# A change to a kernel

A Trainium2 kernel in raw Bass. Each change is traced through the code before it is run; then its result is given, and at the end why.

## The inputs

From the reference program:

~~~python
D_MODEL = 1024
BATCH = 1
SEQ = 512
DEPTH = 1
DEC_BATCH = 8
DEC_SEQ = 8
PAST_LEN = 4096
PAGE_SIZE = 128
D_MIX = D_MODEL
D_POOL = D_MIX // 2
D_CONV = D_MIX - D_POOL
POOL_WINDOWS = (2, 4, 8, 16)
N_POOL_GROUPS = len(POOL_WINDOWS)
POOL_GROUP = D_POOL // N_POOL_GROUPS
POOL_STATE = max(POOL_WINDOWS) - 1
CONV_HEADS = 8
CONV_HEAD_DIM = D_CONV // CONV_HEADS
CONV_W = 3
D_IN = D_POOL + 3 * D_CONV
N_EXPERT_GROUPS = 4
EXPERTS_PER_GROUP = 8
N_EXPERTS = N_EXPERT_GROUPS * EXPERTS_PER_GROUP
TOP_K_IN_GROUP = 2
D_EXPERT = D_MODEL // 2
DEEPNORM_ALPHA = (2.0 * DEPTH) ** 0.25
DEEPNORM_BETA = (8.0 * DEPTH) ** -0.25
LN_EPS = 1e-5
kernel_name = "hymba_pool_shortconv_hiermoe_step"
_drawn_inputs = setup_inputs
def setup_inputs(seed: int = 0) -> dict:
    key = jax.random.key(seed)
    ks = jax.random.split(key, 20)
    f32 = jnp.float32
    nrm = lambda k, shape, s: jax.random.normal(k, shape, f32) * s
    return {
        "x_prompt": nrm(ks[0], (BATCH, SEQ, D_MODEL), 1.0),
        "x_sample": nrm(ks[1], (DEC_BATCH, DEC_SEQ, D_MODEL), 1.0),
        "state_pool": nrm(ks[2], (DEC_BATCH, POOL_STATE, D_POOL), 1.0),
        "state_conv": nrm(ks[3], (DEC_BATCH, CONV_W - 1, D_CONV), 1.0),
        "w_in": nrm(ks[4], (D_MODEL, D_IN), D_MODEL ** -0.5),
        "w_pool_map": nrm(ks[5], (N_POOL_GROUPS, POOL_GROUP, POOL_GROUP), POOL_GROUP ** -0.5),
        "pool_scale": 1.0 + nrm(ks[6], (D_POOL,), 0.02),
        "conv_w": nrm(ks[7], (CONV_W, D_CONV), CONV_W ** -0.5),
        "w_out": nrm(ks[8], (D_MIX, D_MODEL), D_MIX ** -0.5 * DEEPNORM_BETA),
        "ln1_g": 1.0 + nrm(ks[9], (D_MODEL,), 0.02),
        "ln1_b": nrm(ks[10], (D_MODEL,), 0.02),
        "w_group": nrm(ks[11], (D_MODEL, N_EXPERT_GROUPS), D_MODEL ** -0.5),
        "b_group": nrm(ks[12], (N_EXPERT_GROUPS,), 0.01),
        "w_expert": nrm(ks[13], (D_MODEL, N_EXPERTS), D_MODEL ** -0.5),
        "b_expert": nrm(ks[14], (N_EXPERTS,), 0.01),
        "w1": nrm(ks[15], (N_EXPERTS, D_MODEL, D_EXPERT), D_MODEL ** -0.5),
        "w3": nrm(ks[16], (N_EXPERTS, D_MODEL, D_EXPERT), D_MODEL ** -0.5),
        "w2": nrm(ks[17], (N_EXPERTS, D_EXPERT, D_MODEL), D_EXPERT ** -0.5 * DEEPNORM_BETA),
        "ln2_g": 1.0 + nrm(ks[18], (D_MODEL,), 0.02),
        "ln2_b": nrm(ks[19], (D_MODEL,), 0.02),
    }
def setup_inputs(seed=0):
    import zlib
    import numpy as np
    out = dict(_drawn_inputs(seed))
    spreads = {}
    factors = {'pool_scale': 11.355, 'b_group': 8.0, 'b_expert': 22.51, 'ln2_g': 8.368, 'ln2_b': 8.213}
    for name, (base, spread) in spreads.items():
        noise = np.random.default_rng([zlib.crc32(name.encode()), seed]).standard_normal(out[name].shape)
        drawn = base * np.exp(spread * noise) if base else spread * noise
        out[name] = __import__('jax').numpy.asarray(drawn.astype(out[name].dtype))
    for name, factor in factors.items():
        out[name] = (out[name] * factor).astype(out[name].dtype)
    return out
~~~

## The kernel

This version passes the check below. Parts that the changes do not touch are left out, as marked.

~~~python
from contextlib import ExitStack
import concourse.bass as bass
from concourse import mybir
F32 = mybir.dt.float32
F32R = mybir.dt.float32r
BF16 = mybir.dt.bfloat16
I32 = mybir.dt.int32
ALU = mybir.AluOpType
ACT = mybir.ActivationFunctionType
AX = mybir.AxisListType
P = 128
D = 1024
KD = D // P
SEQ = 512
NB, NS = 8, 8
T = SEQ + NB * NS
HALF = T // 2
NT = 5
ROWS = [P, P, P, P, NB * NS]
# ... lines 20 to 28 left out
EG, EPG = 4, 8
E = EG * EPG
NR = EG + E
F = 512
KF = F // P
SLOTS = 64
XTILES = (2 * T) // SLOTS
TILES = E + XTILES
NQ = (T - 1) // SLOTS
ALPHA = 2.0 ** 0.25
# ... lines 39 to 45 stand in the diff
KH = KD // 2
B1, B3, BY, BHT = 0, 1, 2, 5
BX, BXT = (3, 6), (4, 7)
BASE = 16512
X_AT = BASE
BLOCKS_AT = X_AT + 4 * NT * D
# ... lines 52 to 57 stand in the diff
    ctx = ExitStack()
# ... lines 59 to 66 stand in the diff
        x_low = at("x_low", X_AT, NT, D, dt=F32R)
        blocks = at("blocks", BLOCKS_AT, 9, BLK)
# ... lines 69 to 84 left out
        io_flat = at("io", MIX_AT, 6 * D)[:, :]
        x_high = at("x_high", MIX_AT, NT, D, dt=F32R)
# ... lines 87 to 92 stand in the diff
            for size in shape[1:]:
                n *= size
            small[0] += (n + 31) // 32 * 32
            return nc.alloc_sbuf_tensor_at(name, shape, dt, offset=offset)
# ... lines 97 to 100 left out
        ye_mem = sb("ye", [P, 2, DH])
        ident = sb("ident", [P, P])
        before = sb("before", [P, P], BF16)
        ones = sb("ones", [P, P], BF16)
        iota = sb("iota", [P, SLOTS])
# ... lines 106 to 112 stand in the diff
        stats = sb("stats", [P, 2, 6])
        mv = sb("mv", [P, 2])
        rstd = sb("rstd", [P, NT, 2])
        std = sb("std", [P, 1])
# ... lines 117 to 131 stand in the diff
        b_router = ye_flat[:, DP + KD * NR:DP + KD * NR + NR]
        win_a = blocks[:, 7, :].rearrange("p (k c) -> p k c", k=KD)
# ... lines 134 to 152 left out
        counts = equal_flat[:, 0:HIST]
# ... lines 154 to 160 stand in the diff
                    n *= s
                a = next(a for a in areas if a[0] + n <= a[1])
# ... lines 163 to 170 left out
        take = router_memory()
# ... lines 172 to 175 left out
        past_cnt = take(E, NQ)
# ... lines 177 to 179 left out
        e_hot = take(NT, 2, EPG)
        top = take(4, NT)
# ... lines 182 to 198 stand in the diff
        win_loaded = [sem(f"win_loaded{c}") for c in range(1, 4)]
# ... lines 200 to 217 left out
        wout_is_high, wout_is_low = sem("wout_is_high"), sem("wout_is_low")
# ... lines 219 to 225 stand in the diff
        logits_done, logits_kept = sem("logits_done"), sem("logits_kept")
# ... lines 227 to 238 left out
        h1_done = sem("h1_done")
# ... lines 240 to 253 stand in the diff
                return 3 * i + {"w1": 0, "w3": 1, "w2": 2}[kind]
            return 6 * m + {"w1": 2 * i, "w3": 2 * i + 1, "w2": 4 + i}[kind]
        block = ctx.enter_context(nc.Block())
        def wait(eng, semaphore, value):
            if not (isinstance(value, int) and value == 0):
                eng.wait_ge(semaphore, value)
        turn_banks = [4, 5, 0, 1, 2, 3, 4, 5, 2, 3]
        def token_rows(tensor_prompt, tensor_sample, j):
            if j < NT - 1:
                return tensor_prompt[0, j * P:(j + 1) * P, :]
            return tensor_sample.rearrange("b s d -> (b s) d")
        @block.sync
        def _(sp):
# ... lines 267 to 292 left out
            def load_in(b, w, e):
                src = w[e] if isinstance(e, int) else w[bass.DynSlice(e, 1)].rearrange("e d f -> (e d) f")
                sp.dma_start(in_block(b).rearrange("p (g c) f -> p g c f", g=2),
                             src.rearrange("(g p c) f -> p g c f", g=2, c=KH)).then_inc(block_loaded[b], 16)
            def load_out(b, e):
# ... lines 298 to 303 stand in the diff
            sp.dma_start(win_b, win[:, :, DP:2 * DP]).then_inc(win_loaded[2], 16)
# ... lines 305 to 307 left out
            sp.dma_start(win_b, wout[:, :, 512:D]).then_inc(wout_loaded[1], 16)
# ... lines 309 to 315 left out
            sp.wait_ge(out_done, NT)
            load_in(6, w1, 2)
            load_in(7, w3, 2)
            sp.wait_ge(out_done, 2 * NT)
# ... lines 320 to 336 stand in the diff
                else:
                    load_out(b, 2 * m + i - 4)
            for n in range(RING, 6 * PAIRS):
                load_next(n)
# ... lines 341 to 374 stand in the diff
            pe.wait_ge(consts_made, 1)
            def turn_x(j):
                r = ROWS[j]
                pe.wait_ge(x_loaded[j], 16)
                for h in range(2):
# ... lines 380 to 382 left out
                    for i in range(4):
                        mm = pe.transpose(ps[:, b, i * r:(i + 1) * r], x_view[0:r, j, 4 * h + i, :], ident[0:r, 0:r])
# ... lines 385 to 510 left out
            for i in range(NT):
                for j in range(i + 1):
                    mm = pe.matmul(ps[:, 5, i * E:(i + 1) * E], before[:, :] if j == i else ones[:, :], mask[:, j, :],
                                   start=(j == 0), stop=(j == i))
            mm.then_inc(pos_done, 1)
            for j in range(NT):
                mm = pe.matmul(ps[:, 6, 0:E], ones[:, :], mask[:, j, :], start=(j == 0), stop=(j == NT - 1))
            mm.then_inc(count_done, 1)
            def fetch_first(i, before_last=None):
# ... lines 520 to 525 stand in the diff
                    for g in range(2):
                        mm = pe.matmul(ps[64 * g:64 * g + 64, BX[0], :], hot_first[:, i, j, :],
                                       x_tok[:, j, g * DH:(g + 1) * DH], start=(j == 0), stop=(j == NT - 1))
                mm.then_inc(fetched, 1)
            def turn_first(i):
                pe.wait_ge(xe_kept, i + 1)
                v = xe[:, 0, :].rearrange("p (q c) -> p c q", c=KH)
# ... lines 533 to 540 stand in the diff
                            mm = pe.matmul(ps[:, BX[g], :], hot[:, j, :], x[:, j, g * DH:(g + 1) * DH],
                                           start=(j == 0 and x is x_high), stop=(j == NT - 1 and x is x_low))
                    mm.then_inc(fetched, 1)
                    if in_between and g == 0:
                        in_between()
# ... lines 546 to 552 left out
            def into_hidden(kind, b, loads, seq, i):
                done, bank = (h1_done, B1) if kind == "w1" else (h_done, B3)
                w = in_block(b)
                wait(pe, silu_ready if kind == "w1" else h_ready, seq)
                pe.wait_ge(block_loaded[b], loads)
                for k in range(KD):
                    x = xeT[:, k, i * SLOTS:(i + 1) * SLOTS]
                    for g in range(2):
                        mm = pe.matmul(ps[64 * g:64 * g + 64, bank, 0:FH], x, w[:, k, g * FH:(g + 1) * FH],
                                       start=(k == 0), stop=(k == KD - 1))
                mm.then_inc(done, 1)
            def turn_hidden(seq):
                pe.wait_ge(h_ready, seq + 1)
                wait(pe, hT_ready, seq)
                v = h_rows.rearrange("p (q c) -> p c q", c=2)
                for c in range(2):
                    mm = pe.transpose(ps[:, BHT, c * P:(c + 1) * P], v[:, c, :], ident[:, :])
                mm.then_inc(h_turned, 1)
# ... lines 571 to 582 left out
            def first_pair():
# ... lines 584 to 592 left out
                into_hidden("w1", 3, 16, 1, 1)
# ... lines 594 to 600 stand in the diff
                    n = load_of(kind, i, u)
                    return n % RING, rounds * 16 + 16 * (n // RING + 1)
# ... lines 603 to 607 left out
                turn_hidden(s)
# ... lines 609 to 635 stand in the diff
            n_more = pe.value_load(extra[0:1, XTILES:XTILES + 1], min_val=1, max_val=XTILES)
# ... lines 637 to 643 stand in the diff
        @block.scalar
        def _(act):
            def copy(out, in_, **kw):
                return nc.scalar.activation(out, in_, ACT.Copy, **kw)
# ... lines 648 to 752 left out
            def deviation(n, r, eps_):
                act.wait_ge(var_ready, n + 1)
                nc.scalar.activation(std[0:r, :], mv[0:r, 1:2], ACT.Sqrt, bias=eps_[0:r, :]).then_inc(std_ready, 1)
# ... lines 756 to 758 left out
            for j in range(NT):
# ... lines 760 to 766 stand in the diff
            act.wait_ge(diff_ready, 2)
            nc.scalar.activation(top[:, 3, :], top[:, 2, :], ACT.Exp).then_inc(exp_ready, 1)
            def silu_of(seq):
                wait(act, h_ready, seq)
                act.wait_ge(h1_done, seq + 1)
# ... lines 772 to 775 left out
            def keep_xeT_first(i):
                act.wait_ge(xe_turned, i + 1)
                for h in range(2):
                    last = copy(xeT[:, h * KH:(h + 1) * KH, i * SLOTS:(i + 1) * SLOTS],
                                ps[:, BXT[0], :].rearrange("p (c g s) -> p c g s", c=KH, g=2)[:, :, h, :])
                last.then_inc(xeT_ready, 1)
            def keep_xe(m):
                for g in range(2):
                    act.wait_ge(fetched, 2 * m + g + 1)
                    copy(xe[:, g, :], ps[:, BX[g], :]).then_inc(xe_kept, 1)
            def keep_xeT(m):
                for g in range(2):
# ... lines 788 to 840 stand in the diff
# ... lines 841 to 843 left out
            g.affine_select(out=ident[:, :], in_=ident[:, :], compare_op=ALU.not_equal, fill=1.0, base=0,
                            pattern=[[-1, P]], channel_multiplier=1).then_inc(consts_made, 1)
# ... lines 846 to 849 left out
            g.iota(counts, [[1, HIST]], base=1, channel_multiplier=0,
                   allow_small_or_imprecise_dtypes=True).then_inc(fills_made, 1)
# ... lines 852 to 855 left out
# ... lines 856 to 862 stand in the diff
            g.memset(tokval[64:P, NT - 1:NT], 0.0).then_inc(consts_made, 1)
            pool.wait_ge(consts_made, 2)
            for c in range(NG):
# ... lines 866 to 869 left out
                g.tensor_copy(vtail[:, c, HIST:VTAIL].rearrange("p (b t) -> p b t", b=NB),
                              v[:, PV:VEXT].rearrange("p (b t) -> p b t", b=NB)[:, :, NS:]).then_inc(vtail_kept, 1)
            for c in range(NG):
                pool.wait_ge(in_dve, c + 1)
                v = vext[c % 2]
# ... lines 875 to 911 stand in the diff
            steps = [0]
            deviations = [0]
            def settled(ins):
                steps[0] += 1
                ins.then_inc(step, 1)
                dve.wait_ge(step, steps[0])
# ... lines 918 to 1021 left out
            def deviation_of(row, r):
                v.bn_stats(stats[0:r, 0, :], row[:, 0:512])
                settled(v.bn_stats(stats[0:r, 1, :], row[:, 512:D]))
                settled(v.bn_aggr(mv[0:r, :], stats[0:r, :, :].rearrange("p a b -> p (a b)")))
                dve.sem_inc(var_ready, 1)
            def scale_of(r, scale):
                deviations[0] += 1
                dve.wait_ge(std_ready, deviations[0])
                settled(v.reciprocal(scale, std[0:r, :]))
# ... lines 1031 to 1040 left out
            def keep_logits(j):
                r = ROWS[j]
                dve.wait_ge(logits_done, j + 1)
                v.tensor_tensor(logits[0:r, j, :], ps[0:r, 6 + j % 2, 0:NR], b_router[0:r, :], ALU.add).then_inc(logits_kept, 1)
            for j in range(NT):
                residual(0, j).then_inc(out_kept, 1)
            dve.wait_ge(ln1_loaded, 32)
# ... lines 1048 to 1054 stand in the diff
            keep_logits(1)
# ... lines 1056 to 1112 left out
            def make_hot(m, last=False):
                wait(dve, fetched, 2 * m)
                for i in range(2):
                    match_slots(2 * m + i)
                    if not (last and i):
                        move_rel(2 * m + i)
                    sum_choices(2 * m + i, hot[:, :, i * SLOTS:(i + 1) * SLOTS])
# ... lines 1120 to 1148 left out
            v.tensor_scalar(rel[:, :], rel[:, :], -2.0 * SLOTS, None, ALU.add).then_inc(rel_moved, 1)
            v.tensor_tensor(hot_col, row(iota[:, :], A), col.unsqueeze(2).to_broadcast([P, A, SLOTS]), ALU.is_equal)
            settled(v.tensor_tensor(hot_tile, row(iota[:, 0:TILES], A),
# ... lines 1152 to 1160 stand in the diff
            settled(v.tensor_tensor(over[0:1], upto[0:1].unsqueeze(1).to_broadcast([1, XTILES, E]),
                                    iota[0:1, 0:XTILES].unsqueeze(2).to_broadcast([1, XTILES, E]), ALU.is_le))
            settled(v.tensor_reduce(over_n[0:1], over[0:1], AX.X, ALU.add))
# ... lines 1164 to 1175 stand in the diff
                dve.wait_ge(h_done, seq + 1)
                v.scalar_tensor_tensor(h_rows, silu, slot_gate[:, bass.DynSlice(seq, 1)], ps[:, B3, 0:FH],
                                       ALU.mult, ALU.mult).then_inc(h_ready, 1)
            def keep_hT(seq):
                dve.wait_ge(h_turned, seq + 1)
                v.tensor_copy(hT, ps[:, BHT, 0:2 * P].rearrange("p (c s) -> p c s", c=2)).then_inc(hT_ready, 1)
# ... lines 1182 to 1210 stand in the diff
                    dve.wait_ge(fetched, (i + PAIRS) * 2)
                    dve.wait_ge(rel_moved, i + E)
                    dve.wait_ge(hot_ready, i + (E + 1))
                    v.tensor_tensor(equal[:, :, :], iota[:, :].unsqueeze(1).to_broadcast([P, A, SLOTS]),
                                    rel[:, :].unsqueeze(2).to_broadcast([P, A, SLOTS]), ALU.is_equal).then_inc(matched, 1)
                    dve.wait_ge(matched, i + (E + 2))
                    v.tensor_scalar(rel[:, :], rel[:, :], -float(SLOTS), None, ALU.add).then_inc(rel_moved, 1)
# ... lines 1218 to 1238 stand in the diff
def kernel(**inputs):
# ... lines 1240 to 1253 left out
~~~

## The check

Each version is built for the chip and then run in the instruction-level simulator with its race detector on. The run must end, and the outputs must be finite and agree with the reference within bounds. A version can fail by a data race, a semaphore race, a deadlock, NaN or inf, wrong values, a read of memory that it has not written, or a refusal by the build. The simulator fills memory that was never written with NaN and refuses most reads of bytes that still belong to an earlier tile.

## Change 1, to the kernel above

~~~diff
--- before.py
+++ after.py
@@ -39,7 +39,9 @@
 EPS = 1e-5
 PAIR = 2 * SLOTS
 PAIRS = E // 2
-RING = 9
+RING = 8
+YR, ZR = 4, 4
+FAR = 8192.0
 BLK = KD * F
 FH = F // 2
 DH = D // 2
@@ -52,6 +54,7 @@
 MIX_AT = BLOCKS_AT + 4 * 9 * BLK
 HOT_AT = MIX_AT + 4 * NT * D
 SMALL_AT = HOT_AT + 4 * D
+END_AT = BLOCKS_AT + 4 * 8 * BLK
 def build(nc, x_prompt, x_sample, state_pool, state_conv, w_in, w_pool_map, pool_scale, conv_w, w_out,
           ln1_g, ln1_b, w_group, b_group, w_expert, b_expert, w1, w3, w2, ln2_g, ln2_b,
           y_prompt, y_sample, pool_prompt, conv_prompt, pool_sample, conv_sample):
@@ -59,8 +62,10 @@
     with ctx:
         def sem(name):
             return ctx.enter_context(nc.semaphore(name))
-        sums_dram = nc.dram_tensor("expert_sums", (T + SLOTS, D), F32).ap()
-        half_rows = sums_dram.rearrange("t (g d) -> (t g) d", g=2)
+        first_dram = nc.dram_tensor("first_outputs", (T, D), F32).ap()
+        first_rows = first_dram.rearrange("t (g d) -> (t g) d", g=2)
+        prompt_rows = y_prompt[0].rearrange("t (g d) -> (t g) d", g=2)
+        sample_rows = y_sample.rearrange("b s (g d) -> (b s g) d", g=2)
         def at(name, offset, *shape, dt=F32):
             return nc.alloc_sbuf_tensor_at(name, [P, *shape], dt, offset=offset)
         x_tok = at("x_tok", X_AT, NT, D)
@@ -87,6 +92,11 @@
         hot = at("hot", HOT_AT, NT, PAIR, dt=F32R)
         hot_first = at("hot_first", HOT_AT, 2, NT, SLOTS)
         silu = at("silu", HOT_AT + 4 * NT * PAIR, FH)[:, :]
+        final_row = at("final_row", HOT_AT + 4 * NT * PAIR + 4 * FH, TILES, dt=I32)
+        sample_row = at("sample_row", HOT_AT + 4 * NT * PAIR + 4 * FH + 224, TILES, dt=I32)
+        prev_mem = at("prev", END_AT, ZR, DH)
+        ln2 = at("ln2", END_AT + 4 * ZR * DH, 2, DH)
+        ye_more = at("ye_more", END_AT + 4 * (ZR + 2) * DH, 2, DH)
         small = [SMALL_AT]
         def sb(name, shape, dt=F32):
             offset, n = small[0], {F32: 4, I32: 4, BF16: 2}[dt]
@@ -106,7 +116,7 @@
         rev = sb("rev", [P, EPG])
         edges = sb("edges", [P, NQ])
         tokval = sb("tokval", [P, NT])
-        pad_row = sb("pad_row", [P, 1])
+        row_shift = sb("row_shift", [P, 1])
         half_of = sb("half_of", [P, 1])
         chan = sb("chan", [P, NG, 4])
         logits = sb("logits", [P, NT, NR])
@@ -117,15 +127,17 @@
         eps = sb("eps", [P, 2])
         gates = sb("gates", [P, NT, 2])
         rel = sb("rel", [P, 2 * NT])
-        slot_row = sb("slot_row", [P, TILES], I32)
+        first_row = sb("first_row", [P, TILES], I32)
         slot_gate = sb("slot_gate", [P, TILES])
-        scatter_idx = sb("scatter_idx", [P, 1], I32)
+        slot_first = sb("slot_first", [P, TILES])
         extra = sb("extra", [1, XTILES + 1], I32)
         def in_block(b):
             return blocks[:, b, :].rearrange("p (k f) -> p k f", k=KD)
         def out_block(b):
             return blocks[:, b, :].rearrange("p (k d) -> p k d", k=KF)
-        ye = [ye_mem[:, u, :] for u in range(2)]
+        ye = [ye_mem[:, u, :] for u in range(2)] + [ye_more[:, u, :] for u in range(2)]
+        prev = [prev_mem[:, w, :] for w in range(ZR)]
+        row_idx = [rstd[:, j, :].bitcast(I32) for j in (3, 4)]
         ye_flat = ye_mem[:, :, :].rearrange("p a b -> p (a b)")
         w_map = ye_flat[:, 0:NG * P].rearrange("p (g e) -> p g e", g=NG)
         w_router = ye_flat[:, DP:DP + KD * NR].rearrange("p (k c) -> p k c", k=KD)
@@ -154,7 +166,7 @@
         xe = ln1[:, 0, :].rearrange("p (g d) -> p g d", g=2)
         xeT = ln1[:, 1, :].rearrange("p (k s) -> p k s", k=KD)
         def router_memory():
-            areas = [[2734, NT * D]]
+            areas = [[3216, NT * D]]
             def take(*shape):
                 n = 1
                 for s in shape:
@@ -182,17 +194,12 @@
         best = take(NT)
         lift = take(NT)
         cnt, further, upto, first = take(E), take(E), take(E), take(E)
-        pos, quot, base, expert, tile_no, col = [take(NT * 2) for _ in range(6)]
+        pos, quot, base, expert, tile_no, col, later = [take(NT * 2) for _ in range(7)]
         hot_col = io_flat[:, 0:640].rearrange("p (a c) -> p a c", a=10)
         hot_tile = io_flat[:, 640:640 + 10 * TILES].rearrange("p (a c) -> p a c", a=10)
-        slot_val = io_flat[:, 1140:1140 + 20 * TILES].rearrange("p (a b c) -> p a b c", a=10, b=2)
-        over = io_flat[:, 2140:2140 + XTILES * E].rearrange("p (a e) -> p a e", a=XTILES)
+        slot_val = io_flat[:, 1140:1140 + 30 * TILES].rearrange("p (a b c) -> p a b c", a=10, b=3)
+        over = io_flat[:, 2640:2640 + XTILES * E].rearrange("p (a e) -> p a e", a=XTILES)
         over_n = take(XTILES)
-        SHARED = 2
-        head = blocks[:, 0:3, :].rearrange("p a b -> p (a b)")
-        total = head[:, 0:NT * D].rearrange("p (j d) -> p j d", j=NT)
-        normed = head[:, NT * D:NT * 2 * D].rearrange("p (j d) -> p j d", j=NT)
-        ln2 = head[:, NT * 2 * D:NT * 2 * D + 2 * D].rearrange("p (a d) -> p a d", a=2)
         ps = ctx.enter_context(nc.psum_tensor("ps", [P, 8, 512], F32))
         x_loaded = [sem(f"x_loaded{j}") for j in range(NT)]
         value_loaded = [sem(f"value_loaded{c}") for c in range(NG)]
@@ -219,7 +226,7 @@
         tail_turned, tail_kept = sem("tail_turned"), sem("tail_kept")
         tail_stored = sem("tail_stored")
         out_done, out_kept = sem("out_done"), sem("out_kept")
-        x1_ready, x1_stored = sem("x1_ready"), sem("x1_stored")
+        x1_ready = sem("x1_ready")
         var_ready, std_ready = sem("var_ready"), sem("std_ready")
         x1_turned = sem("x1_turned")
         x1T_ready = sem("x1T_ready")
@@ -240,14 +247,18 @@
         h_done, silu_ready, h_ready = sem("h_done"), sem("silu_ready"), sem("h_ready")
         h_turned, hT_ready = sem("h_turned"), sem("hT_ready")
         y_done, y_kept = sem("y_done"), sem("y_kept")
-        index_ready, issued = sem("index_ready"), sem("issued")
-        scattered = sem("scattered")
+        y_filled = sem("y_filled")
+        first_cleared, first_stored = sem("first_cleared"), sem("first_stored")
+        prev_cleared = sem("prev_cleared")
+        prev_loaded = [sem(f"prev_loaded{w}") for w in range(ZR)]
+        prev_added = sem("prev_added")
+        final_ready = sem("final_ready")
+        final_stored = [sem(f"final_stored{w}") for w in range(ZR)]
         ln2_loaded = sem("ln2_loaded")
-        total_loaded = [sem(f"total_loaded{j}") for j in range(NT)]
-        bias_ready, centred = sem("bias_ready"), sem("centred")
-        gained = sem("gained")
-        dve_out, pool_out = sem("dve_out"), sem("pool_out")
-        out_stored = sem("out_stored")
+        index_ready = sem("index_ready")
+        more_loaded, more_stored = sem("more_loaded"), sem("more_stored")
+        more_step, more_seen = sem("more_step"), sem("more_seen")
+        issued = sem("issued")
         step = sem("step")
         def load_of(kind, i, m):
             if isinstance(m, int) and m == 0:
@@ -298,6 +309,8 @@
                 src = w2[e] if isinstance(e, int) else w2[bass.DynSlice(e, 1)].rearrange("e f d -> (e f) d")
                 sp.dma_start(out_block(b).rearrange("p (g c) d -> p g c d", g=2),
                              src.rearrange("(g p c) d -> p g c d", g=2, c=KF // 2)).then_inc(block_loaded[b], 16)
+            for j in range(NT):
+                sp.dma_start(first_dram[j * P:j * P + ROWS[j], :], token_rows(x_prompt, x_sample, j)).then_inc(first_cleared, 16)
             sp.wait_ge(w_low, 4)
             sp.dma_start(win_a, win[:, :, 3 * DP:4 * DP]).then_inc(win_loaded[1], 16)
             sp.wait_ge(w_low, 8)
@@ -320,17 +333,21 @@
             load_in(0, w1, 0)
             load_in(3, w1, 1)
             load_in(4, w3, 1)
-            load_in(8, w1, 3)
-            def load_next(n):
-                b = n % RING
-                freed = n - RING
-                m, i = freed // 6, freed % 6
+            for g in range(2):
+                half = slice(g * DH, (g + 1) * DH)
+                sp.dma_start(ln2[64 * g:64 * g + 64, 0, :], ln2_g[half].partition_broadcast(SLOTS)).then_inc(ln2_loaded, 16)
+                sp.dma_start(ln2[64 * g:64 * g + 64, 1, :], ln2_b[half].partition_broadcast(SLOTS)).then_inc(ln2_loaded, 16)
+            def block_free(n):
+                m, i = (n - RING) // 6, (n - RING) % 6
                 if m == 0:
                     sp.wait_ge((h1_done, h_done, y_done)[i % 3], i // 3 + 1)
                 elif i < 4:
                     sp.wait_ge((h1_done, h_done)[i % 2], 2 * m + i // 2 + 1)
                 else:
                     sp.wait_ge(y_done, 2 * m + i - 3)
+            def load_next(n):
+                b = n % RING
+                block_free(n)
                 m, i = n // 6, n % 6
                 if i < 4:
                     load_in(b, (w1, w3)[i % 2], 2 * m + i // 2)
@@ -341,34 +358,19 @@
             sp.wait_ge(extra_ready, 1)
             n_more = sp.value_load(extra[0:1, XTILES:XTILES + 1], min_val=1, max_val=XTILES)
             e = sp.value_load(extra[0:1, 0:1], min_val=0, max_val=E - 1)
-            sp.wait_ge(h_done, E - 2)
-            load_in(6, w1, e)
-            sp.wait_ge(y_done, E - 3)
-            load_in(7, w3, e)
-            sp.wait_ge(y_done, E - 2)
-            load_out(8, e)
+            block_free(6 * PAIRS)
+            load_in(0, w1, e)
+            block_free(6 * PAIRS + 1)
+            load_in(1, w3, e)
+            block_free(6 * PAIRS + 2)
+            load_out(2, e)
             with sp.If(n_more > 1):
                 with sp.Fori(1, n_more) as v:
                     sp.wait_ge(y_done, v + E)
                     e = sp.value_load(extra[0:1, bass.DynSlice(v, 1)], min_val=0, max_val=E - 1)
-                    load_in(6, w1, e)
-                    load_in(7, w3, e)
-                    load_out(8, e)
-            sp.wait_ge(h1_done, E)
-            sp.dma_start(ln2[:, 0, :], ln2_g.partition_broadcast(P)).then_inc(ln2_loaded, 16)
-            sp.dma_start(ln2[:, 1, :], ln2_b.partition_broadcast(P)).then_inc(ln2_loaded, 16)
-            sp.wait_ge(y_done, E)
-            sp.wait_ge(scattered, n_more * 16 + 16 * E)
-            for j in range(NT):
-                r = ROWS[j]
-                sp.dma_start(total[0:r, j], sums_dram[j * P:j * P + r]).then_inc(total_loaded[j], 16)
-            for j in (0, 2, 1, 3, 4):
-                if j < SHARED:
-                    sp.wait_ge(pool_out, j + 1)
-                else:
-                    sp.wait_ge(dve_out, j - SHARED + 1)
-                sp.dma_start(token_rows(y_prompt, y_sample, j), normed[0:ROWS[j], j, :]).then_inc(out_stored, 16)
-            sp.wait_ge(out_stored, 16 * NT)
+                    load_in(0, w1, e)
+                    load_in(1, w3, e)
+                    load_out(2, e)
         @block.tensor
         def _(pe):
             x_view = x_tok[:, :, :].rearrange("p j (q k) -> p j k q", k=KD)
@@ -520,6 +522,7 @@
                 pe.wait_ge(hot_ready, i + 1)
                 if i:
                     pe.wait_ge(xe_kept, i)
+                    pe.wait_ge(y_filled, i)
                 for j in range(NT):
                     if before_last and j == NT - 1:
                         before_last()
@@ -533,8 +536,9 @@
                 for c in range(KH):
                     mm = pe.transpose(ps[:, BXT[0], c * P:(c + 1) * P], v[:, c, :], ident[:, :])
                 mm.then_inc(xe_turned, 1)
-            def fetch_pair(m, hot_due, in_between=None):
+            def fetch_pair(m, hot_due, filled, in_between=None):
                 pe.wait_ge(hot_ready, hot_due)
+                pe.wait_ge(y_filled, filled)
                 for g in range(2):
                     for j in range(NT):
                         for x in (x_high, x_low):
@@ -594,7 +598,7 @@
                 into_hidden("w3", 4, 16, 1, 1)
                 pe.wait_ge(x_low_ready, NT)
                 pe.wait_ge(table_ready, 1)
-                fetch_pair(1, 4, lambda: turn_hidden(1))
+                fetch_pair(1, 4, 2, lambda: turn_hidden(1))
                 down(5, 16, 1, lambda: turn_pair(1))
             def pair(m, u, rounds):
                 def where(kind, i):
@@ -609,27 +613,29 @@
                 into_hidden("w3", *where("w3", 1), s + 1, 1)
                 down(*where("w2", 0), s)
                 turn_hidden(s + 1)
-                fetch_pair(m + 1, 2 * m + 4)
+                fetch_pair(m + 1, 2 * m + 4, 2 * m + 2)
                 down(*where("w2", 1), s + 1, lambda: turn_pair(m + 1))
             def extra_tile(v):
                 s = E + v
-                into_hidden("w1", 6, 16 * (v + 11), s, 0)
-                into_hidden("w3", 7, 16 * (v + 11), s, 0)
+                into_hidden("w1", 0, 16 * (v + 13), s, 0)
+                into_hidden("w3", 1, 16 * (v + 13), s, 0)
                 turn_hidden(s)
-                down(8, 16 * (v + 11), s)
+                down(2, 16 * (v + 13), s)
             def token_table():
                 pe.wait_ge(table_rhs_ready, 1)
                 for a in range(2 * NT):
                     for g in range(2):
-                        mm = pe.matmul(ps[64 * g:64 * g + 64, 7, 0:2 * TILES], hot_col[:, a, :],
+                        mm = pe.matmul(ps[64 * g:64 * g + 64, 7, 0:3 * TILES], hot_col[:, a, :],
                                        slot_val[:, a, :, :].rearrange("p b c -> p (b c)"), start=(a == 0),
                                        stop=(a == 2 * NT - 1))
                 mm.then_inc(table_done, 1)
             keep_warm(12)
             first_pair()
-            with pe.Fori(0, PAIRS // 3) as n:
-                for u in (1, 2, 3):
-                    pair(n * 3 + u, u, n * 2)
+            with pe.Fori(0, 3) as n:
+                for u in (1, 2, 3, 4):
+                    pair(n * 4 + u, u, n * 3)
+            for m in (13, 14, 15):
+                pair(m, m, 0)
             pe.wait_ge(xeT_ready, 2 * PAIRS + 2)
             extra_tile(0)
             pe.wait_ge(extra_ready, 1)
@@ -637,7 +643,7 @@
             with pe.If(n_more > 1):
                 with pe.Fori(1, n_more) as v:
                     m = v + PAIRS
-                    fetch_pair(m, v + (2 * PAIRS + 2))
+                    fetch_pair(m, v + (2 * PAIRS + 2), v + E)
                     turn_pair(m)
                     pe.wait_ge(xeT_ready, 2 * m + 2)
                     extra_tile(v)
@@ -760,7 +766,6 @@
                 if j + 1 < NT:
                     deviation(j + 1, ROWS[j + 1], eps[:, 0:1])
                 act.wait_ge(x1_ready, j + 1)
-                act.dma_start(sums_dram[j * P:(j + 1) * P, :], x_tok[:, j, :]).then_inc(x1_stored, 16)
                 keep_x1T(j)
             act.wait_ge(diff_ready, 1)
             nc.scalar.activation(g_exp, g_tmp, ACT.Exp).then_inc(exp_ready, 1)
@@ -788,53 +793,72 @@
                     act.wait_ge(xe_turned, 2 * m + g + 1)
                     copy(xeT[:, g * KH:(g + 1) * KH, :],
                          ps[:, BXT[g], :].rearrange("p (c s) -> p c s", c=KH)).then_inc(xeT_ready, 1)
-            def keep_y(u, seq):
-                wait(act, scattered, (seq - 1) * 16 if not isinstance(seq, int) or seq > 1 else 0)
-                act.wait_ge(y_done, seq + 1)
-                copy(ye[u], ps[:, BY, :]).then_inc(y_kept, 1)
+            def fill_first():
+                copy(ye[0], ps[:, BX[0], :]).then_inc(y_filled, 1)
+            def fill_second():
+                nc.scalar.activation(ye[1], ps[:, BX[0], :], ACT.Identity, scale=slot_first[:, 1:2]).then_inc(y_filled, 1)
+            def fill_y(u, i, t):
+                for g in range(2):
+                    half = slice(64 * g, 64 * g + 64)
+                    last = nc.scalar.activation(ye[u][half, :], ps[64 * i:64 * i + 64, BX[g], :], ACT.Identity,
+                                                scale=slot_first[64 * i:64 * i + 64, bass.DynSlice(t, 1)])
+                last.then_inc(y_filled, 1)
+            def y_free(t):
+                if t >= YR:
+                    act.wait_ge(first_stored, 16 * (t - YR + 1))
+                    wait(act, prev_added, t - YR)
             def high_of_x1(j):
                 copy(x_high[:, j, :], x_tok[:, j, :]).then_inc(x_high_ready, 1)
+            def spread(t):
+                act.wait_ge(var_ready, t + NT)
+                nc.scalar.activation(std[:, :], rstd[:, 1, 1:2], ACT.Sqrt, bias=eps[:, 1:2]).then_inc(std_ready, 1)
+            def fill_pair(m):
+                for i in range(2):
+                    y_free(2 * m + i)
+                    fill_y((2 * m + i) % YR, i, 2 * m + i)
             def pair(m):
                 s = 2 * m
                 silu_of(s)
                 silu_of(s + 1)
-                keep_y(0, s)
+                spread(s - 1)
                 keep_xe(m + 1)
                 keep_xeT(m + 1)
-                keep_y(1, s + 1)
+                if m + 1 < PAIRS:
+                    fill_pair(m + 1)
+                else:
+                    y_free(E)
+                    fill_y(E % YR, 0, E)
+                spread(s)
             keep_xe_first(0)
+            fill_first()
             keep_xeT_first(0)
             silu_of(0)
             act.wait_ge(table_ready, 1)
             for j in range(NT):
                 high_of_x1(j)
             keep_xe_first(1)
+            fill_second()
             keep_xeT_first(1)
-            keep_y(0, 0)
             silu_of(1)
             keep_xe(1)
             keep_xeT(1)
-            keep_y(1, 1)
-            with act.Fori(1, PAIRS) as m:
+            fill_pair(1)
+            for m in range(1, PAIRS):
                 pair(m)
             silu_of(E)
-            keep_y(0, E)
+            spread(E - 1)
+            spread(E)
             act.wait_ge(extra_ready, 1)
             n_more = act.value_load(extra[0:1, XTILES:XTILES + 1], min_val=1, max_val=XTILES)
             with act.If(n_more > 1):
                 with act.Fori(1, n_more) as v:
                     keep_xe(v + PAIRS)
                     keep_xeT(v + PAIRS)
+                    act.wait_ge(first_stored, (v + E) * 16)
+                    act.wait_ge(prev_added, v + (E - 1))
+                    fill_y(1, 0, v + E)
                     silu_of(v + E)
-                    act.wait_ge(scattered, (v + E) * 16)
-                    keep_y(1, v + E)
-            for j in range(NT):
-                r = ROWS[j]
-                deviation(NT + j, r, eps[:, 1:2])
-                if j < SHARED:
-                    act.wait_ge(bias_ready, j + 1)
-                    nc.scalar.activation(normed[0:r, j, :], total[0:r, j, :], ACT.Identity, bias=rstd[0:r, j, 1:2],
-                                         scale=rstd[0:r, j, 0:1]).then_inc(centred, 1)
+                    spread(v + E)
         @block.gpsimd
         def _(pool):
             g = nc.gpsimd
@@ -856,7 +880,6 @@
             g.iota(iota[:, :], [[1, SLOTS]], base=0, channel_multiplier=0, allow_small_or_imprecise_dtypes=True)
             g.iota(rev[:, :], [[-1, EPG]], base=EPG, channel_multiplier=0, allow_small_or_imprecise_dtypes=True)
             g.iota(edges[:, :], [[SLOTS, NQ]], base=SLOTS, channel_multiplier=0, allow_small_or_imprecise_dtypes=True)
-            g.iota(pad_row[:, :], [[0, 1]], base=T + 1, channel_multiplier=1, allow_small_or_imprecise_dtypes=True)
             g.iota(tokval[:, :], [[P, NT]], base=1, channel_multiplier=1,
                    allow_small_or_imprecise_dtypes=True).then_inc(fills_made, 1)
             pool.wait_ge(fills_made, 4)
@@ -875,37 +898,74 @@
                 g.tensor_copy(utail[:, c, 0:CHIST], v[:, PU - CHIST:PU])
                 g.tensor_copy(utail[:, c, CHIST:UTAIL].rearrange("p (b t) -> p b t", b=NB),
                               v[:, PU:UEXT].rearrange("p (b t) -> p b t", b=NB)[:, :, NS:]).then_inc(utail_kept, 1)
-            def add_outputs(u, seq):
-                wait(pool, scattered, seq * 16)
-                g.tensor_copy(scatter_idx[:, :], slot_row[:, bass.DynSlice(seq, 1)]).then_inc(index_ready, 1)
-                pool.wait_ge(index_ready, seq + 1)
-                pool.wait_ge(y_kept, seq + 1)
-                pool.sem_inc(issued, 1)
-                g.indirect_dma_start(out=half_rows[:, :],
-                                     out_offset=bass.IndirectOffsetOnAxis(ap=scatter_idx[:, 0:1], axis=0),
-                                     in_=ye[u], in_offset=None, bounds_check=last_row,
-                                     oob_is_err=True, compute_op=ALU.add).then_inc(scattered, 16)
-            last_row = pool.to_reg(2 * (T + SLOTS) - 1)
+            def rows_at(idx):
+                return bass.IndirectOffsetOnAxis(ap=idx, axis=0)
+            def store_first(u, idx):
+                return g.indirect_dma_start(out=first_rows[:, :], out_offset=rows_at(idx), in_=ye[u], in_offset=None,
+                                            bounds_check=last_row, oob_is_err=False)
+            def load_prev(w, idx):
+                return g.indirect_dma_start(out=prev[w], out_offset=None, in_=first_rows[:, :], in_offset=rows_at(idx),
+                                            bounds_check=last_row, oob_is_err=False)
+            def send_prompt(w, idx):
+                return g.indirect_dma_start(out=prompt_rows[:, :], out_offset=rows_at(idx), in_=prev[w], in_offset=None,
+                                            bounds_check=last_prompt_row, oob_is_err=False)
+            def send_sample(w, idx):
+                return g.indirect_dma_start(out=sample_rows[:, :], out_offset=rows_at(idx), in_=prev[w], in_offset=None,
+                                            bounds_check=last_sample_row, oob_is_err=False)
+            def store(t):
+                pool.wait_ge(y_kept, t + 1)
+                store_first(t % YR, first_row[:, t:t + 1]).then_inc(first_stored, 16)
+            def load(t):
+                w = (t - 1) % ZR
+                pool.wait_ge(first_stored, 16 * t)
+                wait(pool, final_stored[w], 32 * ((t - 1) // ZR))
+                load_prev(w, final_row[:, t:t + 1]).then_inc(prev_loaded[w], 16)
+            def send(t):
+                w = (t - 1) % ZR
+                pool.wait_ge(final_ready, t)
+                send_prompt(w, final_row[:, t:t + 1]).then_inc(final_stored[w], 16)
+                send_sample(w, sample_row[:, t:t + 1]).then_inc(final_stored[w], 16)
+            last_row = pool.to_reg(2 * T - 1)
+            last_prompt_row = pool.to_reg(2 * SEQ - 1)
+            last_sample_row = pool.to_reg(2 * NB * NS - 1)
+            pool.wait_ge(out_done, 2 * NT)
+            g.memset(prev_mem[:, :, :], 0.0).then_inc(prev_cleared, 1)
             pool.wait_ge(table_ready, 1)
-            pool.wait_ge(x1_stored, 16 * NT)
-            for seq in range(2):
-                add_outputs(seq, seq)
-            with pool.Fori(1, PAIRS) as m:
-                for u in range(2):
-                    add_outputs(u, 2 * m + u)
-            add_outputs(0, E)
+            pool.wait_ge(prev_cleared, 1)
+            pool.wait_ge(first_cleared, 16 * NT)
+            store(0)
+            load(1)
+            store(1)
+            load(2)
+            for t in range(2, E):
+                store(t)
+                send(t - 1)
+                load(t + 1)
+            send(E - 1)
+            send(E)
+            store(E)
             pool.wait_ge(extra_ready, 1)
             n_more = pool.value_load(extra[0:1, XTILES:XTILES + 1], min_val=1, max_val=XTILES)
+            for w in range(ZR):
+                pool.wait_ge(final_stored[w], 32 * (E // ZR))
             with pool.If(n_more > 1):
                 with pool.Fori(1, n_more) as v:
-                    add_outputs(1, v + E)
-            pool.wait_ge(ln2_loaded, 32)
-            for j in range(SHARED):
-                row = normed[0:ROWS[j], j, :]
-                pool.wait_ge(centred, j + 1)
-                g.tensor_tensor(row, row, ln2[0:ROWS[j], 0, :], ALU.mult).then_inc(gained, 1)
-                pool.wait_ge(gained, j + 1)
-                g.tensor_tensor(row, row, ln2[0:ROWS[j], 1, :], ALU.add).then_inc(pool_out, 1)
+                    g.tensor_copy(row_idx[0][:, 0:1], first_row[:, bass.DynSlice(v + E, 1)]).then_inc(index_ready, 1)
+                    g.tensor_copy(row_idx[0][:, 1:2], final_row[:, bass.DynSlice(v + E, 1)]).then_inc(index_ready, 1)
+                    g.tensor_copy(row_idx[1][:, 0:1], sample_row[:, bass.DynSlice(v + E, 1)]).then_inc(index_ready, 1)
+                    pool.wait_ge(index_ready, v * 3)
+                    pool.wait_ge(first_stored, (v + E) * 16)
+                    pool.sem_inc(issued, 1)
+                    load_prev(0, row_idx[0][:, 1:2]).then_inc(more_loaded, 16)
+                    pool.wait_ge(y_kept, v + (E + 1))
+                    pool.sem_inc(issued, 1)
+                    store_first(1, row_idx[0][:, 0:1]).then_inc(first_stored, 16)
+                    pool.wait_ge(final_ready, v + E)
+                    pool.sem_inc(issued, 1)
+                    send_prompt(0, row_idx[0][:, 1:2]).then_inc(more_stored, 16)
+                    send_sample(0, row_idx[1][:, 0:1]).then_inc(more_stored, 16)
+                    pool.wait_ge(more_stored, v * 32)
+                    pool.wait_ge(first_stored, (v + (E + 1)) * 16)
         @block.vector
         def _(dve):
             v = nc.vector
@@ -1048,7 +1108,7 @@
             dve.wait_ge(router_loaded, 64)
             dve.wait_ge(consts_made, 2)
             settled(v.tensor_scalar(half_of[:, :], tokval[:, 0:1], float(SLOTS + 1), None, ALU.is_ge))
-            v.scalar_tensor_tensor(pad_row[:, :], half_of[:, :], -float(SLOTS), pad_row[:, :], ALU.mult, ALU.add)
+            v.tensor_scalar(row_shift[:, :], half_of[:, :], -2.0, None, ALU.add)
             for j in range(4):
                 norm1(j)
             keep_logits(0)
@@ -1152,9 +1212,19 @@
                                     tile_no.unsqueeze(2).to_broadcast([P, A, TILES]), ALU.is_equal))
             hot4 = hot_tile.rearrange("p (n k) c -> p n k c", k=2)
             val5 = slot_val.rearrange("p (n k) b c -> p n k b c", k=2)
+            seq_no = tile_no.rearrange("p (n k) -> p n k", k=2)
+            after = later.rearrange("p (n k) -> p n k", k=2)
+            for k in range(2):
+                last = v.tensor_tensor(after[:, :, k], seq_no[:, :, k], seq_no[:, :, 1 - k], ALU.is_gt)
+            settled(last)
+            for k in range(2):
+                last = v.tensor_tensor(after[:, :, k], after[:, :, k], tokval[:, :], ALU.mult)
+            settled(last)
             for k in range(2):
                 v.tensor_tensor(val5[:, :, k, 0, :], hot4[:, :, k, :],
                                 tokval[:, :].unsqueeze(2).to_broadcast([P, NT, TILES]), ALU.mult)
+                v.tensor_tensor(val5[:, :, k, 2, :], hot4[:, :, k, :],
+                                after[:, :, k].unsqueeze(2).to_broadcast([P, NT, TILES]), ALU.mult)
                 last = v.tensor_tensor(val5[:, :, k, 1, :], hot4[:, :, k, :],
                                        gates[:, :, k].unsqueeze(2).to_broadcast([P, NT, TILES]), ALU.mult)
             last.then_inc(table_rhs_ready, 1)
@@ -1164,12 +1234,19 @@
             v.tensor_scalar(extra[0:1, 0:XTILES], over_n[0:1], float(E - 1), None, ALU.min)
             v.tensor_scalar(extra[0:1, XTILES:XTILES + 1], upto[0:1, E - 1:E], 1.0, None, ALU.max).then_inc(extra_ready, 1)
             dve.wait_ge(table_done, 1)
-            token = ps[:, 7, 0:TILES]
-            empty = past_cnt.rearrange("p e q -> p (e q)")[:, 0:TILES]
+            token, again = ps[:, 7, 0:TILES], ps[:, 7, 2 * TILES:3 * TILES]
+            none, line, far = [past_cnt.rearrange("p e q -> p (e q)")[:, i * TILES:(i + 1) * TILES] for i in range(3)]
             v.tensor_copy(slot_gate[:, :], ps[:, 7, TILES:2 * TILES])
-            settled(v.tensor_scalar(empty, token, 0.0, pad_row[:, :], ALU.is_equal, ALU.mult))
-            settled(v.scalar_tensor_tensor(empty, token, -1.0, empty, ALU.add, ALU.add))
-            settled(v.tensor_scalar(slot_row[:, :], empty, 2.0, half_of[:, :], ALU.mult, ALU.add))
+            v.tensor_scalar(slot_first[:, :], again, 0.0, None, ALU.is_equal)
+            v.tensor_copy(line, token)
+            settled(v.tensor_scalar(far, again, 2.0, row_shift[:, :], ALU.mult, ALU.add))
+            settled(v.scalar_tensor_tensor(far, slot_first[:, :], FAR, far, ALU.mult, ALU.add))
+            settled(v.tensor_tensor(none, line, again, ALU.is_equal))
+            v.tensor_copy(final_row[:, :], far)
+            settled(v.tensor_scalar(line, line, 2.0, row_shift[:, :], ALU.mult, ALU.add))
+            settled(v.scalar_tensor_tensor(first_row[:, :], none, FAR, line, ALU.mult, ALU.add))
+            settled(v.tensor_scalar(none, far, float(2 * SEQ), FAR, ALU.is_lt, ALU.mult))
+            settled(v.scalar_tensor_tensor(sample_row[:, :], far, -float(2 * SEQ), none, ALU.add, ALU.add))
             dve.sem_inc(table_ready, 1)
             def products(seq):
                 dve.wait_ge(silu_ready, seq + 1)
@@ -1182,29 +1259,62 @@
             def low_of_x1(j):
                 dve.wait_ge(x_high_ready, j + 1)
                 v.tensor_tensor(x_low[:, j, :], x_tok[:, j, :], x_high[:, j, :], ALU.subtract).then_inc(x_low_ready, 1)
+            def add_y(u, seq):
+                dve.wait_ge(y_filled, seq + 1)
+                dve.wait_ge(y_done, seq + 1)
+                v.tensor_tensor(ye[u], ye[u], ps[:, BY, :], ALU.add).then_inc(y_kept, 1)
+            own, other, both_of, gap = mv[:, :], rstd[:, 0, :], rstd[:, 1, :], rstd[:, 2, :]
+            def finish(t, u, w, in_order):
+                in_order(v.tensor_tensor(prev[w], prev[w], ye[u], ALU.add))
+                dve.sem_inc(prev_added, 1)
+                in_order(v.bn_stats(stats[:, 0, :], prev[w]))
+                in_order(v.bn_aggr(own, stats[:, 0, :]))
+                v.tensor_copy(other[0:64, :], own[64:128, :])
+                in_order(v.tensor_copy(other[64:128, :], own[0:64, :]))
+                v.tensor_tensor(both_of, own, other, ALU.add)
+                in_order(v.tensor_tensor(gap, own, other, ALU.subtract))
+                in_order(v.scalar_tensor_tensor(gap[:, 0:1], gap[:, 0:1], 0.25, gap[:, 0:1], ALU.mult, ALU.mult))
+                v.tensor_scalar(gap[:, 1:2], both_of[:, 0:1], 0.5, None, ALU.mult)
+                in_order(v.scalar_tensor_tensor(both_of[:, 1:2], both_of[:, 1:2], 0.5, gap[:, 0:1], ALU.mult, ALU.add))
+                dve.sem_inc(var_ready, 1)
+                v.scalar_tensor_tensor(prev[w], prev[w], gap[:, 1:2], ln2[:, 0, :], ALU.subtract, ALU.mult)
+                dve.wait_ge(std_ready, t + NT)
+                in_order(v.reciprocal(gap[:, 0:1], std[:, :]))
+                v.scalar_tensor_tensor(prev[w], prev[w], gap[:, 0:1], ln2[:, 1, :], ALU.mult, ALU.add).then_inc(final_ready, 1)
+            def final(t):
+                w = (t - 1) % ZR
+                dve.wait_ge(prev_loaded[w], 16 * ((t - 1) // ZR + 1))
+                if t == 1:
+                    dve.wait_ge(ln2_loaded, 64)
+                finish(t, t % YR, w, settled)
             products(0)
             keep_hT(0)
             make_hot(1)
-            dve.wait_ge(x1_stored, 16 * NT)
+            add_y(0, 0)
             for j in range(NT):
                 low_of_x1(j)
             products(1)
             keep_hT(1)
             make_hot(2)
-            with dve.Fori(1, PAIRS - 2) as m:
-                for i in range(2):
-                    products(2 * m + i)
-                    keep_hT(2 * m + i)
-                make_hot(m + 2)
-            for i in range(2):
-                products(2 * PAIRS - 4 + i)
-                keep_hT(2 * PAIRS - 4 + i)
-            make_hot(PAIRS, True)
-            for i in range(2):
-                products(2 * PAIRS - 2 + i)
-                keep_hT(2 * PAIRS - 2 + i)
+            add_y(1, 1)
+            for m in range(1, PAIRS):
+                products(2 * m)
+                keep_hT(2 * m)
+                final(2 * m - 1)
+                products(2 * m + 1)
+                add_y(2 * m % YR, 2 * m)
+                keep_hT(2 * m + 1)
+                if m < PAIRS - 2:
+                    make_hot(m + 2)
+                elif m == PAIRS - 2:
+                    make_hot(PAIRS, True)
+                final(2 * m)
+                add_y((2 * m + 1) % YR, 2 * m + 1)
             products(E)
             keep_hT(E)
+            final(E - 1)
+            add_y(E % YR, E)
+            final(E)
             n_more = dve.value_load(extra[0:1, XTILES:XTILES + 1], min_val=1, max_val=XTILES)
             with dve.If(n_more > 1):
                 with dve.Fori(1, n_more) as i:
@@ -1218,21 +1328,15 @@
                     v.tensor_tensor(hot[:, :, 0:SLOTS], both[:, :, 0, :], both[:, :, 1, :], ALU.add).then_inc(hot_ready, 1)
                     products(i + E)
                     keep_hT(i + E)
-            for j in range(NT):
-                r, row_j = ROWS[j], total[0:ROWS[j], j, :]
-                scale, bias = rstd[0:r, j, 0:1], rstd[0:r, j, 1:2]
-                dve.wait_ge(total_loaded[j], 16)
-                deviation_of(row_j, r)
-                if j < SHARED:
-                    scale_of(r, scale)
-                    v.scalar_tensor_tensor(bias, mv[0:r, 0:1], -1.0, scale, ALU.mult, ALU.mult).then_inc(bias_ready, 1)
-                else:
-                    if j == SHARED:
-                        dve.wait_ge(ln2_loaded, 32)
-                    v.scalar_tensor_tensor(row_j, row_j, mv[0:r, 0:1], ln2[0:r, 0, :], ALU.subtract, ALU.mult)
-                    scale_of(r, scale)
-                    v.scalar_tensor_tensor(normed[0:r, j, :], row_j, scale, ln2[0:r, 1, :], ALU.mult,
-                                           ALU.add).then_inc(dve_out, 1)
+                    add_y(1, i + E)
+                    dve.wait_ge(more_loaded, i * 16)
+                    count = [0]
+                    def in_order(ins):
+                        count[0] += 1
+                        ins.then_inc(more_step, 1)
+                        dve.wait_ge(more_step, i * 8 + (count[0] - 8))
+                        dve.sem_inc(more_seen, 1)
+                    finish(i + E, 1, 0, in_order)
 _INS = ["x_prompt", "x_sample", "state_pool", "state_conv", "w_in", "w_pool_map", "pool_scale", "conv_w", "w_out",
         "ln1_g", "ln1_b", "w_group", "b_group", "w_expert", "b_expert", "w1", "w3", "w2", "ln2_g", "ln2_b"]
 _OUTS = [(1, SEQ, D), (NB, NS, D), (1, HIST, DP), (1, CHIST, DP), (NB, HIST, DP), (NB, CHIST, DP)]
~~~

### Trace

1. Hunks in order.
- RING 9→8; YR=ZR=4, FAR=8192. END_AT = the start of block 8.
- `sums_dram` becomes `first_dram`, with row views of the outputs.
- `final_row`, `sample_row`, `prev`, `ln2`, `ye_more` are added; `row_shift`, `first_row`, `slot_first` replace small tiles; `row_idx` aliases `rstd` rows 3 and 4.
- The router area moves to 3216; `slot_val` gets a third column set.
- Semaphores are swapped.
- SP: `first_dram` prefill, ln2 loads, new ring, extra tiles in blocks 0–2, final phase removed.
- PE: `y_filled` waits, bank 7 width 3*TILES, loop 3×4 pairs plus three.
- ACT: `keep_y` becomes fills of `ye` from BX; `spread` computes the deviation.
- Pool: store, load and send replace the accumulate.
- DVE: index arithmetic, `add_y`, `finish`, unrolled pairs.

2. Space. A block is 4096*4 = 16384 bytes. prev takes 4*512*4 = 8192, ln2 4096, ye_more 4096, which fills block 8 exactly. TILES = 32+18 = 50, so `final_row` covers 3584..3784 and `sample_row` 3808..4008 of HOT's 4096 bytes, past `silu`'s end at 3584. `slot_val` ends at 1140+1500 = 2640, and `over` at 2640+576 = 3216, the new area start. The sum of all `take` calls and of the small area has lines left out, so neither can be formed.

3. Does anything still use block 8? The `ln2` loads follow `sp.wait_ge(out_done, 2 * NT)`, and the memset of `prev_mem` has the same wait on Pool. `ye_more` is first written by tile 2. Load 8 now goes to block 0 through `block_free(8)`, which waits for h1_done≥1.

4. Ring counts. Four pairs make 24 loads, or 3 rounds of 8, matching `pair(n * 4 + u, u, n * 3)`. At n=0, u=1, loads 6..11 use blocks 6,7,0..3. A middle trip n=1, u=1 is pair 5, whose loads 30..35 match base loads 6..11 plus 3 rounds. The last load, 95, needs 16*12. Extra loads 96–98 fall in blocks 0–2 with 16*13, which `16 * (v + 13)` gives at v=0. `block_free(96)` is y_done≥29, the end of load 88's expert 28; 97 needs 30, and 98 needs h1_done≥31. These agree.

5. Index arithmetic. Token id+1 gives line = 2(id+1)+half-2 = 2·id+half. A first choice has again=0, so `far` is 8190 or 8191, beyond 1151; a second choice gives 2·id+half. `none` is 1 for a second choice or an empty slot, which throws `first_row` past the bound. `sample_row` is far-1024 for a sample token and at least 7166 otherwise, beyond 127. No index is negative. A token's two experts lie in different tiles, so `is_gt` marks one of them.

6. PSUM operands: each DVE instruction of the table has at most one PSUM input. Bank 7 holds 150 fp32 columns, under 512. PE waits for `table_ready` before `fetch_pair(1, ...)`, and that increment follows settled operations.

7. Fill and BX reuse. `fetch_pair(m+1)` waits for y_filled 2m+2, the fills of pair m's two tiles. `y_free(t)` demands first_stored 16*(t-3) and prev_added t-4. For t=4, ye[0] has no final, and zero is skipped. At t=32 the waits are 464 and 28. The overwrite side of `ye` is guarded.

8. Does the three-engine cycle block? For pair m, `final(2m-1)` needs `load(2m-1)`, issued after `store(2m-2)` and `send(2m-3)`, both from earlier DVE work. Its std_ready comes from ACT's `spread(s - 1)`, after two silus that need only `products(2m)` and PE's first-layer matmuls. `spread(s)` comes after `fill_pair(m + 1)`, which needs prev_added up to 2m-1, already done. No cycle appears in the printed lines.

9. Semaphore values: var_ready is NT after norm1, so t+NT is the t-th final. `finish` calls `in_order` eight times, matching `i * 8 + (count[0] - 8)`. final_stored[w] ends at 32*8 for tiles 1..32. Two sends share it, but only the full 32 is awaited.

10. DRAM. `load(t+1)` can still run when `store(t+1)` is issued; both touch `first_rows`. The load reads tokens whose first choice is in a tile ≤t, and the store writes those whose first choice is t+1, so the rows are disjoint. How the detector treats runtime row lists is not visible. `load(t+1)` itself waits for first_stored 16*(t+1), so its data has landed.

11. Now `ye` on DVE. The writer is `v.tensor_tensor(ye[u], ye[u], ps[:, BY, :], ALU.add).then_inc(y_kept, 1)`. The reader is `in_order(v.tensor_tensor(prev[w], prev[w], ye[u], ALU.add))`. Which wait sits between them for the same tile? DVE never waits on y_kept.
- Odd tile 2m+1: the next iteration runs `products(2m+2)` and `keep_hT(2m+2)`. The h_turned wait depends on h_ready from that later `products`, so a DVE instruction younger than the add has completed. Ordered, given DVE's in-order queue.
- Even tile, m≤14: `make_hot` lies between; its body is partly left out, but the printed twin waits on `matched` after its own compare.
- m=15, tile 30: no `make_hot`. After `add_y(2, 30)` comes `keep_hT(31)`, whose h_turned depends on `products(31)`, older than the add. `final(30)` waits for prev_loaded[1]≥128, from `load(30)`, which of the stores needs only 0..29. None of these implies that the add finished.

12. Tile 32 is barer: `add_y(E % YR, E)` is followed at once by `final(E)`. Its sole wait is prev_loaded[3]≥128. `load(32)` is issued in Pool's t=31 iteration, after `store(31)` and `send(30)`, hence on y_kept 32, not 33. ye[0] is written by one DVE instruction and read by the next with nothing between. `settled` inside `finish` waits only after that read.

13. Could DVE's own order cover it? The Trainium skill's Vector engine page says that the drain between operations is not a visibility fence, and that a same-engine read after write wants a semaphore. The kernel follows that elsewhere, even elementwise: `settled(last)` stands between `is_gt` and the multiply by `tokval`. Equal element order may give right values on this schedule, but no ordering edge exists. The extra loop repeats it: `add_y(1, i + E)`, then `more_loaded`, incremented by a load issued before the y_kept wait.

14. Weighing: indices, ring, space in block 8 and progress hold up. The unordered accesses to `ye` at tiles 30 and 32 occur on every run, whatever the routing. Pairs 0–14 come through first, so tile 30 is where it should be met, with tile 32 certain to lack a wait. The forecast is a data race on `ye` between DVE's `add_y` and `finish`. The remaining doubt is whether the detector counts adjacent instructions of one engine as ordered.

Verdict before the run: it fails with a data race (chance of passing: 33 in 100).

### Result

The version failed with a data race.

~~~text
RaceCondition: Single-core race (core 0)
READ(ye_more_71) without proper synchronization with prior op WRITE(ye_more_71) which is DVE instruction #823, but this READ is only synchronized with DVE instructions through #822.
Prior Instruction I-5838 : DVE TensorTensor wait:S[y_done]>=31 out=[dt.float32@ye_more_71_set:[[1024, 128], [1, 512]]] in=[dt.float32@ye_more_71_set:[[1024, 128], [1, 512]], dt.float32@ps_set+1024:[[4096, 128], [1, 512]]] op=AluOpType.add  update:S[y_kept]++1
Current Instruction I-5842 : DVE TensorTensor wait:S[prev_loaded1]>=128 out=[dt.float32@prev_69_set+512:[[2048, 128], [1, 512]]] in=[dt.float32@prev_69_set+512:[[2048, 128], [1, 512]], dt.float32@ye_more_71_set:[[1024, 128], [1, 512]]] op=AluOpType.add  update:S[step]++1
~~~

## Trying a fix

Step 11 found this, and step 12 its twin. Instruction #823, with `y_done` at 31, is `add_y(2, 30)` into `ye_more`; the read under `prev_loaded1` at 128 is `final(30)`, ordered only through #822. A `y_kept` wait in `finish` also covers tile 32 and the extra loop.

~~~diff
--- before.py
+++ after.py
@@ -1266,4 +1266,5 @@
             own, other, both_of, gap = mv[:, :], rstd[:, 0, :], rstd[:, 1, :], rstd[:, 2, :]
             def finish(t, u, w, in_order):
+                dve.wait_ge(y_kept, t + 1)
                 in_order(v.tensor_tensor(prev[w], prev[w], ye[u], ALU.add))
                 dve.sem_inc(prev_added, 1)
~~~

At each `finish`, tiles 0 to t have been added and no later one, so `y_kept` reaches exactly t + 1; the add needs nothing from that `finish`, hence no new deadlock. The next add follows the wait. In the extra loop the value is i + E + 1, the form `add_y` already uses. The remaining doubt is a later fault: tile 32 or the extra loop's index copies and dynamic waits, which the first run never reached. Chance of passing: 66 in 100.

The patched version passed the check.

The run confirms that with `dve.wait_ge(y_kept, t + 1)` the pairs, tile 32 and the end are reached without a fault; the patched version was not run on a chip. The patch cures the fault and gives up no part of the change. For odd tiles below 32 the wait on `h_turned` in the next `keep_hT` had already closed the gap, so there the new wait is redundant. The same holds for even tiles up to 28 if `make_hot`, partly left out, waits as its printed twin does. Whether the extra loop ran depends on `n_more > 1`, which the result does not show.

## Why change 1 failed

The message and the Trainium skill's Vector engine page both show that for a DVE read after a DVE write program order is not enough; here, with no explicit drain between the two, the read needs a wait. Before the change no DVE instruction read an expert's output from `ye`: ACT wrote it in `keep_y`, and Pool waited for `y_kept` before its DMA read it. The change put both the add and a reader of its result on DVE and gave DVE no wait on `y_kept`.

Harm on a chip is unclear. The page measured stale reads without a semaphore, but says one intervening DVE operation removes them; `keep_hT(31)`'s copy intervenes at tile 30, nothing at tile 32.

The trace in hindsight. Step 11 decided it: it named tile 30, its wait on prev_loaded[1] and the missing `make_hot`. Steps 12 and 13 add tile 32 and the extra loop, which the patched version covers as well.

The result settles step 14's doubt: the detector does not count program order between two DVE compute instructions as ordering. The patched version, which adds one wait, supports the closures of ring, indices, progress and DRAM rows, though only in the simulator and for these inputs. Step 9's start value of var_ready and step 11's `make_hot` rest partly on left-out lines. Step 2 left the small-area sum open; the build accepted it.

To carry over. When one DVE instruction reads what an earlier DVE instruction wrote, in a loop or outside one, find for each trip and each place the wait that implies the writer's completion, above all in last trips where a conditional block such as `make_hot` drops out.
